# A change to a kernel

A Trainium2 kernel in Tile for eight cores. Each change is traced through the code before it is run; then its result is given, and at the end why.

## The inputs

From the reference program:

~~~python
D_MODEL = 1024
BATCH = 1
SEQ = 512
DEPTH = 1
CTX_LEN = 256
GRID_W = 64
W_R = 1280
H_R = 5
BW = W_R // H_R
LRU_C = 8.0
CONV_R = 4
CONV_R_LEFT = 2
W_G = 1024
H_G = 8
GC = W_G // H_G
CHUNK = 128
D_FF = 2816
N_MOD = 6
EPS = 1e-6
OFF_RX = 0
OFF_RG = OFF_RX + W_R
OFF_U = OFF_RG + W_R
OFF_V = OFF_U + W_G
OFF_GR = OFF_V + W_G
OFF_GG = OFF_GR + D_MODEL
N_IN = OFF_GG + D_MODEL
kernel_name = "hybrid_rglru_gmlp_convffn_diffusion_block"
_first_inputs = setup_float32
_narrow_inputs = setup_float32
~~~

The reference program's inputs, by name, type and shape, before any split over the cores:

~~~text
x: bfloat16 [1, 512, 1024]
c: bfloat16 [1, 1024]
ctx: bfloat16 [1, 256, 1024]
c_ctx: bfloat16 [1024]
w_mod: bfloat16 [1, 1024, 6144]
b_mod: bfloat16 [1, 6144]
g_norm1: bfloat16 [1, 1024]
w_in: bfloat16 [1, 1024, 6656]
conv_w: bfloat16 [1, 4, 1280]
conv_b: bfloat16 [1, 1280]
lru_lam: bfloat16 [1, 2, 1280]
lru_wa: bfloat16 [1, 2, 5, 256, 256]
lru_ba: bfloat16 [1, 2, 1280]
lru_wx: bfloat16 [1, 2, 5, 256, 256]
lru_bx: bfloat16 [1, 2, 1280]
g_v: bfloat16 [1, 1024]
w_s: bfloat16 [1, 8, 128, 128]
b_s: bfloat16 [1, 128, 8]
w_pr: bfloat16 [1, 1280, 1024]
w_pg: bfloat16 [1, 1024, 1024]
w_out: bfloat16 [1, 1024, 1024]
g_norm2: bfloat16 [1, 1024]
w_up: bfloat16 [1, 1024, 5632]
ffn_conv_w: bfloat16 [1, 3, 3, 2816]
ffn_conv_b: bfloat16 [1, 2816]
w_down: bfloat16 [1, 2816, 1024]
g_final: bfloat16 [1024]
~~~

## The kernel

This version passes the check below. Lines that stand in the diff are not repeated here, as marked.

~~~python
from concourse import mybir
import concourse.bass as bass
from concourse.masks import make_identity
BF = mybir.dt.bfloat16
F32 = mybir.dt.float32
AF = mybir.ActivationFunctionType
OP = mybir.AluOpType
ET = mybir.EngineType
GROUP = [list(range(8))]
HEAD_SRC = [0, 2, 4, 5, 7]
EPS = 1e-6
NLE = "natural_log_exp_and_others"
UORD = (0, 2, 1, 3)
def input_shard_spec():
    return {}
def kernel(tc, ins, outs):
    nc = tc.nc
    out = outs[0]
    V, S, G, T, SY = nc.vector, nc.scalar, nc.gpsimd, nc.tensor, nc.sync
    def send(dst, src, name, **kw):
        with tc.collective(replica_groups=GROUP, shared_outs=[dst], sems=1) as cc:
            (recv,) = cc.sems
            n = cc.remote_dma_broadcast_einops(dst, src, remote_sem=recv, **kw)
            cc.wait_inc(recv, n, acquire=[dst])
    with (tc.sbuf_pool(name="sb", bufs=1) as sb, tc.psum_pool(name="ps", bufs=1) as ps,
          tc.manual_schedule(engines={ET.SP, ET.Activation, ET.PE, ET.DVE, ET.Pool})):
# ... lines 27 to 39 stand in the diff
        ident = t([128, 128], BF, "ident")
        r8 = lambda v: v.rearrange("(k p) -> k p", p=128)
        S.dma_start(out=crow[0:8, :], in_=r8(ins["c"][0]))
        S.dma_start(out=crow[8:16, :], in_=r8(ins["c_ctx"]))
        S.dma_start(out=rows[0:48, :], in_=r8(ins["b_mod"][0]))
        S.dma_start(out=rows[48:56, :], in_=r8(ins["g_norm1"][0]))
        S.preload_act_table_set(NLE)
        def index(eng):
            p = eng.snap(eng.partition_id(), min_val=0, max_val=7)
            h = nc.s_assert_within(eng.snap((p * 5) >> 3), 0, 4, skip_runtime_bounds_check_because="core index is below 8")
            return p, h
        pid, head = index(SY)
        make_identity(nc, ident[:])
        pidg, headg = index(G)
        lrow = t([11, 256], BF, "lrow")
        frow = t([10, 352], BF, "frow")
        bsrow = t([1, 128], BF, "bsrow")
        wsq = t([128, 128], BF, "wsq")
        hs_ = bass.ds(headg * 256, 256)
        G.dma_start(out=lrow[0:4, :], in_=ins["conv_w"][0][:, hs_])
        G.dma_start(out=lrow[4:5, :], in_=ins["conv_b"][0:1, hs_])
        G.dma_start(out=lrow[5:7, :], in_=ins["lru_lam"][0][:, hs_])
        G.dma_start(out=lrow[7:9, :], in_=ins["lru_ba"][0][:, hs_])
        G.dma_start(out=lrow[9:11, :], in_=ins["lru_bx"][0][:, hs_])
        wmA = t([128, 8, 256], BF, "wmA", "W4")
        wmB = t([128, 8, 512], BF, "wmB", "W8")
        xc = t([128, 6, 1024], BF, "xc", "X12")
        xo = t([64, 1024], BF, "xo")
        wr = t([128, 8, 1024], BF, "wr", "W16")
        wa = t([128, 2, 2, 256], BF, "wa")
        wx = t([128, 2, 2, 256], BF, "wx")
        wpr = t([128, 10, 1024], BF, "wpr", "W20")
        wpg = t([128, 8, 1024], BF, "wpg", "P16")
        wmod = ins["w_mod"][0].rearrange("(k p) n -> p k n", p=128)
        win = ins["w_in"][0].rearrange("(k p) n -> p k n", p=128)
        for k in range(0, 8, 4):
            SY.dma_start(out=wmA[:, k:k + 4, :], in_=wmod[:, k:k + 4, bass.ds(pid * 256, 256)])
        for i in range(4):
            SY.dma_start(out=xc[:, 2 + i, :], in_=ins["x"][0][i * 128:(i + 1) * 128, :])
        onesb = t([128, 128], BF, "onesb")
# ... lines 80 to 85 stand in the diff
        for i in range(2):
            V.memset(pxp[i][:], 0.0)
        def warm(n, mov):
            p = bank("warm")
            for j in range(n):
                T.matmul(p[:], onesb[:], mov, start=(j == 0), stop=(j == n - 1))
        pc = bankb("pc")
        T.transpose(pc[:, 0:16], crow[:], ident[0:16, 0:16])
        e1 = t([128, 16], F32, "e1")
        S.activation(e1[:], pc[:, 0:16], AF.Exp, scale=-1.0)
        V.tensor_scalar(e1[:], e1[:], 1.0, None, OP.add)
        V.reciprocal(e1[:], e1[:])
        sc = t([128, 2, 8], BF, "sc")
        V.tensor_tensor(sc[:].rearrange("p a b -> p (a b)"), pc[:, 0:16], e1[:], OP.mult)
        def modcol(dst, w, blk, ncol):
            for k in range(8):
                T.matmul(dst, w[:, k, blk * 128:(blk + 1) * 128], sc[:, 0:ncol, k], start=(k == 0), stop=(k == 7))
        pm = bank("pm")
        for m in range(2):
            modcol(pm[:, 2 * m:2 * m + 2], wmA, m, 2)
        mA = t([128, 4], F32, "mA")
        V.tensor_copy(mA[:], pm[:, 0:4])
        V.tensor_copy(wr[:, 0, 0:1], mA[:, 0:1])
        gA = t([128, 16, 2], F32, "gA")
        send(gA[:].rearrange("p (r j) c -> p r (j c)", j=2), mA[:], "gA", repeat="R p f -> S p R f")
        prow = bankb("prow")
        T.transpose(prow[:, 0:56], rows[:], ident[0:56, 0:56])
        for i in range(2):
            T.transpose(prow[:, 64 + 12 * i:75 + 12 * i], lrow[:, i * 128:(i + 1) * 128], ident[0:11, 0:11])
        cols = t([128, 73], F32, "cols")
        lcol = t([128, 2, 12], F32, "lcol")
        warm(8, pxp[0][:, 0:512])
        G.dma_start(out=rows2[0:8, :], in_=r8(ins["g_norm2"][0]))
        G.dma_start(out=rows2[8:16, :], in_=r8(ins["g_final"]))
        G.dma_start(out=rows2[16:17, :], in_=ins["g_v"][0:1, bass.ds(pidg * 128, 128)])
        G.dma_start(out=frow[0:9, :], in_=ins["ffn_conv_w"][0].rearrange("a b c -> (a b) c")[:, bass.ds(pidg * 352, 352)])
        G.dma_start(out=frow[9:10, :], in_=ins["ffn_conv_b"][0:1, bass.ds(pidg * 352, 352)])
        G.dma_start(out=wsq[:], in_=ins["w_s"][0][bass.ds(pidg, 1)].rearrange("o a b -> (o a) b"))
        G.dma_start(out=bsrow[:], in_=ins["b_s"][0][:, bass.ds(pidg, 1)].rearrange("a o -> o a"), allow_slow_non_contiguous=True)
        gpad = [t([128, 10, 66], BF, f"gpad{i}") for i in range(3)]
        for i in range(3):
            G.memset(gpad[i][:], 0.0)
        for k in range(0, 8, 4):
            SY.dma_start(out=wr[:, k:k + 4, 0:256], in_=win[:, k:k + 4, bass.ds(head * 256, 256)])
        for i in range(2):
            SY.dma_start(out=xc[:, i, :], in_=ins["ctx"][0][i * 128:(i + 1) * 128, :])
        for k in range(0, 8, 4):
            SY.dma_start(out=wr[:, k:k + 4, 512:640], in_=win[:, k:k + 4, bass.ds(pid * 128 + 3584, 128)])
        for d in range(2):
            SY.dma_start(out=wa[:, d], in_=ins["lru_wa"][0][d, bass.ds(head, 1)].rearrange("o (k p) j -> p (o k) j", p=128))
            SY.dma_start(out=wx[:, d], in_=ins["lru_wx"][0][d, bass.ds(head, 1)].rearrange("o (k p) j -> p (o k) j", p=128))
        for k in range(0, 8, 4):
            SY.dma_start(out=wr[:, k:k + 4, 640:768], in_=win[:, k:k + 4, bass.ds(pid * 128 + 2560, 128)])
        SY.dma_start(out=xo[:], in_=ins["x"][0][bass.ds(pid * 64, 64), :])
        for k in range(0, 8, 4):
            SY.dma_start(out=wr[:, k:k + 4, 768:1024], in_=win[:, k:k + 4, bass.ds(pid * 256 + 4608, 256)])
        for k in range(0, 8, 4):
            SY.dma_start(out=wr[:, k:k + 4, 256:512], in_=win[:, k:k + 4, bass.ds(head * 256 + 1280, 256)])
        for k in range(0, 8, 2):
            SY.dma_start(out=wmB[:, k:k + 2, :], in_=wmod[:, k:k + 2, bass.ds(pid * 512 + 2048, 512)])
        for k in range(8):
            SY.dma_start(out=wpg[:, k, :], in_=ins["w_pg"][0][k * 128:(k + 1) * 128, :])
        for k in range(10):
            SY.dma_start(out=wpr[:, k, :], in_=ins["w_pr"][0][k * 128:(k + 1) * 128, :])
        ss = t([128, 6], F32, "ss")
        rs1 = t([128, 6], F32, "rs1")
        xs = t([128, 6, 1024], BF, "xs", "X16")
        def square(i, eng):
            if eng is S:
                S.activation(xs[:, i, :], xc[:, i, :], AF.Square, accum_out=ss[:, i:i + 1])
            else:
                V.scalar_tensor_tensor(xs[:, i, :], xc[:, i, :], 1.0, xc[:, i, :], OP.mult, OP.mult, accum_out=ss[:, i:i + 1])
        def rstd(i):
            s = slice(i, i + 2)
            S.activation(rs1[:, s], ss[:, s], AF.Ln, scale=1.0 / 1024, bias=epst[:])
            S.activation(rs1[:, s], rs1[:, s], AF.Exp, scale=-0.5)
        def scale(i):
            V.tensor_scalar(xs[:, i, :], xc[:, i, :], rs1[:, i:i + 1], None, OP.mult)
        square(2, S)
        square(3, V)
        rstd(2)
        square(4, S)
        V.tensor_copy(cols[:, 0:56], prow[:, 0:56])
        V.tensor_copy(lcol[:, :, 0:11], prow[:, 64:88].rearrange("p (a b) -> p a b", a=2)[:, :, 0:11])
        square(5, V)
        scale(2)
        scale(3)
        rstd(4)
        cdiag = t([128, 8, 128], BF, "cdiag")
        for j in range(4):
            for i in range(2):
                G.tensor_scalar(cdiag[:, 2 * j + i, :], ident[:], lcol[:, i, j:j + 1], None, OP.mult)
# ... lines 178 to 184 stand in the diff
        s1 = t([128, 2, 8], F32, "s1")
        V.tensor_tensor(gA[:], gA[:], cols[:, 0:16].unsqueeze(2).to_broadcast([128, 16, 2]), OP.add)
        for c in range(2):
            V.scalar_tensor_tensor(s1[:, c, :], gA[:, 8:16, c], 1.0, cols[:, 48:56], OP.add, OP.mult)
        def evac_x(k):
            dst, src = hT[:, k, 256:768], phx[k // 2][:, k % 2, :]
            if (k // 2) % 2 == 0:
                S.activation(dst, src, AF.Identity, scale=s1[:, 0, k:k + 1], bias=gA[:, k, 0:1])
            else:
                V.tensor_scalar(dst, src, s1[:, 0, k:k + 1], gA[:, k, 0:1], OP.mult, OP.add)
        square(0, S)
        KO = (0, 2, 1, 3, 4, 6, 5, 7)
        for k in KO:
            evac_x(k)
        square(1, V)
        rstd(0)
        scale(0)
        scale(1)
        prx = [bank(f"prx{i}") for i in range(2)]
        for n, k in enumerate(KO):
            for i in range(2):
                T.matmul(prx[i][:], wr[:, k, i * 128:(i + 1) * 128], hT[:, k, 256:768], start=(n == 0), stop=(n == 7))
        phc = [ps.tile([128, 4, 256], BF, name=f"phc{j}", tag="big", bufs=2) for j in range(2)]
        for i in range(2):
            for k in range(8):
                T.transpose(phc[k // 4][:, k % 4, i * 128:(i + 1) * 128], xs[:, i, k * 128:(k + 1) * 128], ident[:])
        S.copy(pxp[0][:, 261:773], prx[0][:])
        V.tensor_copy(pxp[1][:, 261:773], prx[1][:])
        for k in (0, 4, 1, 5, 2, 6, 3, 7):
            dst, src = hT[:, k, 0:256], phc[k // 4][:, k % 4, :]
            if k < 4:
                S.activation(dst, src, AF.Identity, scale=s1[:, 1, k:k + 1], bias=gA[:, k, 1:2])
            else:
                V.tensor_scalar(dst, src, s1[:, 1, k:k + 1], gA[:, k, 1:2], OP.mult, OP.add)
        xr = [t([128, 1024], BF, f"xr{i}") for i in range(2)]
        pcx = []
        for i in range(2):
            p = bank(f"pcx{i}")
# ... lines 223 to 229 stand in the diff
        sp = t([128, 2, 2], F32, "sp")
        ab = t([128, 2, 2], F32, "ab")
        S.activation(ab[:], lcol[:, :, 5:7], AF.Abs)
        S.activation(ab[:], ab[:], AF.Exp, scale=-1.0)
        S.activation(ab[:], ab[:], AF.Ln, bias=1.0)
        V.tensor_scalar(sp[:], lcol[:, :, 5:7], -1.0, 0.0, OP.mult, OP.max)
        V.tensor_tensor(sp[:], sp[:], ab[:], OP.add)
        V.tensor_scalar(sp[:], sp[:], -4.0, None, OP.mult)
        hb = t([128, 2, 4], F32, "hb")
# ... lines 239 to 298 stand in the diff
                pp[nm] = p = big("pg" + nm)
                for (o, a, n) in (((512, 256, 512),) if d == 0 else ((0, 256, 512),)):
                    for k in range(2):
                        T.matmul(p[:, o:o + n], w[:, d, k, i * 128:(i + 1) * 128], xr[k][:, a:a + n], start=(k == 0), stop=(k == 1))
            for nm, w in (("r", wa), ("i", wx)):
                p = pp[nm]
                full = p[:, 256:1024] if d == 0 else p[:, 0:768]
                for (o, a, n) in (((256, 0, 256),) if d == 0 else ((512, 768, 256),)):
                    for k in range(2):
                        T.matmul(p[:, o:o + n], w[:, d, k, i * 128:(i + 1) * 128], xr[k][:, a:a + n], start=(k == 0), stop=(k == 1))
                if nm == "r":
                    S.activation(aall[:, u, :], full, AF.Tanh, scale=0.5, bias=hb[:, i, d:d + 1])
                else:
                    gi[u] = t([128, 768], BF, f"gi{u}")
# ... lines 313 to 398 stand in the diff
        wup = t([128, 8, 2, 352], BF, "wup", "X12")
        wu = ins["w_up"][0].rearrange("(k p) (g n) -> p k g n", p=128, g=2)
        for k in range(0, 8, 2):
            for g in range(2):
                SY.dma_start(out=wup[:, k:k + 2, g, :], in_=wu[:, k:k + 2, g, bass.ds(pid * 352, 352)])
        for k in range(8):
            SY.dma_start(out=wout[:, k, :], in_=ins["w_out"][0][k * 128:(k + 1) * 128, :])
        wd0 = t([128, 8, 1024], BF, "wd0", "W16")
        wd1 = t([128, 6, 1024], BF, "wd1", "W12")
        wd2 = t([128, 6, 1024], BF, "wd2", "A12")
        wd3 = t([128, 4, 1024], BF, "wd3", "W8")
        wdt = {}
        for r in range(8):
            wdt[0, r] = wd0[:, r, :]
            wdt[1, r] = wd1[:, r, :] if r < 6 else wd3[:, r - 6, :]
            wdt[2, r] = wd2[:, r, :] if r < 6 else wd3[:, r - 4, :]
        def loaddown(i):
            n = 128 if i < 2 else 96
            for r in range(8):
                SY.dma_start(out=wdt[i, r][0:n, :], in_=ins["w_down"][0][r * 352 + i * 128:r * 352 + i * 128 + n, :])
        def hold(i, src):
# ... lines 420 to 447 stand in the diff
                bb = 4 * h + b
                for k in range(8):
                    T.matmul(po[:, b * 64:(b + 1) * 64], wout[:, k, bb * 128:(bb + 1) * 128], mm[:, k, :], start=(k == 0), stop=(k == 7))
            for b in range(4):
                bb = 4 * h + b
                V.scalar_tensor_tensor(x1[:, bb, :], po[:, b * 64:(b + 1) * 64], m2h[:, bb:bb + 1], x1[:, bb, :], OP.mult, OP.add)
            S.activation(sq[:, 4 * h:4 * h + 4, :], x1[:, 4 * h:4 * h + 4, :], AF.Square)
        for k in range(8):
            T.matmul(pss[:, 0:64], onesb[:], sq[:, k, :], start=(k == 0), stop=(k == 7))
        r2 = t([128, 64], F32, "r2")
        S.activation(r2[:], pss[:, 0:64], AF.Ln, scale=1.0 / 1024, bias=epst[:])
        S.activation(r2[:], r2[:], AF.Exp, scale=-0.5)
        h2o = t([128, 8, 64], BF, "h2o")
        h2 = [t([128, 8, 4, 64], BF, f"h2{h}", "W20" if h == 0 else "h2b") for h in range(2)]
        for h in range(2):
            hh = slice(4 * h, 4 * h + 4)
            V.tensor_tensor(mg[:, hh, :], x1[:, hh, :], r2[:].unsqueeze(1).to_broadcast([128, 4, 64]), OP.mult)
            for k in range(4 * h, 4 * h + 4):
                if k % 4 >= 2:
                    S.activation(h2o[:, k, :], mg[:, k, :], AF.Identity, scale=s2[:, k:k + 1], bias=gB[:, 8 + k:9 + k])
                else:
                    V.tensor_scalar(h2o[:, k, :], mg[:, k, :], s2[:, k:k + 1], gB[:, 8 + k:9 + k], OP.mult, OP.add)
        S.preload_act_table(AF.Gelu_apprx_tanh)
        with tc.collective(replica_groups=GROUP, shared_outs=[h2[0][:], h2[1][:]], sems=2) as cc:
            ns = []
            for h in range(2):
                ns.append(cc.remote_dma_broadcast_einops(h2[h][:].rearrange("p r k f -> p r (k f)"), h2o[:, 4 * h:4 * h + 4, :].rearrange("p k f -> p (k f)"),
                                                         remote_sem=cc.sems[h], repeat="R p f -> S p R f"))
            for h in range(2):
                cc.wait_inc(cc.sems[h], ns[h], acquire=[h2[h][:]])
        warm(10, h2o[:].rearrange("p a b -> p (a b)"))
        hold(1, h2[1][0:96, 0, 0, 0:1])
        hold(2, h2[1][0:96, 0, 0, 0:1])
        loaddown(1)
        loaddown(2)
        N3 = (128, 128, 96)
        pfg = [bank(f"pfg{i}") for i in range(3)]
        def upmm(p, g, i, ks):
# ... lines 486 to 525 stand in the diff
        for i in range(3):
            n = N3[i]
            for b in range(8):
                for r in range(8):
                    T.matmul(z[:, b * 64:(b + 1) * 64], wdt[i, r][0:n, b * 128:(b + 1) * 128], rC[i][0:n, r, :],
                             start=(i == 0 and b == 0 and r == 0), stop=(i == 2 and b == 7 and r == 7))
        x2 = t([128, 512], BF, "x2")
        sq2 = t([128, 512], BF, "sq3", "sq")
        pt = big("pt")
        for k in range(8):
            c = slice(k * 64, k * 64 + 64)
# ... lines 537 to 543 stand in the diff
            T.matmul(pt[0:64, k * 128:(k + 1) * 128], x2[:, k * 64:(k + 1) * 64], gfd[:, k, :], start=True, stop=True)
        r3 = t([64, 1], F32, "r3")
        S.activation(r3[:], ps3[0:64, 0:1], AF.Ln, scale=1.0 / 1024, bias=epst[0:64, :])
        S.activation(r3[:], r3[:], AF.Exp, scale=-0.5)
        yo = t([64, 1024], BF, "yo", "yl")
        ya = t([64, 2, 8, 512], BF, "ya", "P16")
        ov = out[0].rearrange("(r t) (h d) -> t h r d", t=64, h=2)
        S.activation(yo[:, 0:512], pt[0:64, 0:512], AF.Identity, scale=r3[:])
        V.tensor_scalar(yo[:, 512:1024], pt[0:64, 512:1024], r3[:], None, OP.mult)
        for h in range(2):
            send(ya[:, h], yo[:, h * 512:(h + 1) * 512], "ya", repeat="R p f -> S p R f")
            for r in range(0, 8, 4):
                SY.dma_start(out=ov[:, h, r:r + 4, :], in_=ya[:, h, r:r + 4, :])
~~~

## The check

Each version is built for the chip and then run in the instruction-level simulator with its race detector on. The run must end, and the outputs must be finite and agree with the reference within bounds. A version can fail by a data race, a semaphore race, a deadlock, NaN or inf, wrong values, a read of memory that it has not written, or a refusal by the build. The simulator fills memory that was never written with NaN and refuses most reads of bytes that still belong to an earlier tile. Tile gives a tile its slot at its first write; tiles of one tag take their slots in the order in which the code first writes them, while other ready work may be reordered; a deadlock over slots is found when the kernel is built.

## Change 1, to the kernel above

~~~diff
--- before.py
+++ after.py
@@ -27,13 +27,13 @@
         def t(shape, dt, name, tag=None):
             return sb.tile(shape, dt, name=name, tag=tag or name)
         def bank(name):
-            return ps.tile([128, 512], F32, name=name, tag="one", bufs=4)
+            return ps.tile([128, 512], F32, name=name, tag="one", bufs=3)
         def bankb(name):
-            return ps.tile([128, 1024], BF, name=name, tag="one", bufs=4)
+            return ps.tile([128, 1024], BF, name=name, tag="aux", bufs=1)
+        def aux(name):
+            return ps.tile([128, 512], F32, name=name, tag="aux", bufs=1)
         def big(name):
             return ps.tile([128, 1024], F32, name=name, tag="big", bufs=2)
-        def bigb(name):
-            return ps.tile([128, 2048], BF, name=name, tag="big", bufs=2)
         crow = t([16, 128], BF, "crow")
         rows = t([56, 128], BF, "rows")
         rows2 = t([17, 128], BF, "rows2")
@@ -80,6 +80,8 @@
         V.memset(onesb[:], 1.0)
         epst = t([128, 1], F32, "epst")
         V.memset(epst[:], EPS)
+        eps4 = t([128, 1], F32, "eps4")
+        V.memset(eps4[:], 4 * EPS)
         qt = t([128, 1], F32, "qt")
         V.memset(qt[:], 0.25)
         pxp = [t([128, 776], BF, f"pxp{i}") for i in range(2)]
@@ -178,7 +180,7 @@
         scale(4)
         scale(5)
         hT = t([128, 8, 768], BF, "hT", "W12")
-        phx = [ps.tile([128, 2, 512], BF, name=f"phx{j}", tag="big" if j % 2 else "one", bufs=2 if j % 2 else 4) for j in range(4)]
+        phx = [ps.tile([128, 2, 512], BF, name=f"phx{j}", tag="big" if j % 2 else "one", bufs=2 if j % 2 else 3) for j in range(4)]
         for i in range(4):
             for k in range(8):
                 T.transpose(phx[k // 2][:, k % 2, i * 128:(i + 1) * 128], xs[:, 2 + i, k * 128:(k + 1) * 128], ident[:])
@@ -223,7 +225,7 @@
             for j in range(4):
                 T.matmul(p[:], cdiag[:, 2 * j + i, :], pxp[i][:, 259 + j:771 + j], start=(j == 0), stop=(j == 3))
             pcx.append(p)
-        prc = [bank(f"prc{i}") for i in range(2)]
+        prc = [big(f"prc{i}") for i in range(2)]
         for i in range(2):
             for k in range(8):
                 T.matmul(prc[i][:, 0:256], wr[:, k, i * 128:(i + 1) * 128], hT[:, k, 0:256], start=(k == 0), stop=(k == 7))
@@ -239,60 +241,51 @@
         V.tensor_scalar(hb[:], lcol[:, :, 7:11], 0.5, None, OP.mult)
         S.activation(xr[0][:, 256:768], pcx[0][:], AF.Identity, bias=lcol[:, 0, 4:5])
         V.tensor_scalar(xr[1][:, 256:768], pcx[1][:], lcol[:, 1, 4:5], None, OP.add)
+        S.preload_act_table_set("exp_and_others")
         pv = bank("pv")
-        for n in range(4):
+        def vmm(n):
             for k in range(8):
                 T.matmul(pv[:, n * 128:(n + 1) * 128], hT[:, k, 256 + n * 128:384 + n * 128], wr[:, k, 512:640], start=(k == 0), stop=(k == 7))
-        S.preload_act_table(AF.Gelu_apprx_tanh)
+        vmm(0)
+        vmm(1)
         S.copy(pxp[0][:, 2:258], prc[0][:, 0:256])
         V.tensor_copy(pxp[1][:, 2:258], prc[1][:, 0:256])
-        pcc = [bank(f"pcc{i}") for i in range(2)]
-        pf = bankb("pf")
-        for i in range(3):
-            n = 128 if i < 2 else 96
-            T.transpose(pf[0:n, i * 10:i * 10 + 10], frow[:, i * 128:i * 128 + n], ident[0:10, 0:10])
-        T.transpose(pf[:, 128:256], wsq[:], ident[:])
-        T.transpose(pf[:, 256:273], rows2[:], ident[0:17, 0:17])
-        for k in range(8):
-            T.transpose(pf[:, 512 + k * 64:576 + k * 64], xo[:, k * 128:(k + 1) * 128], ident[0:64, 0:64])
+        pcc = [big(f"pcc{i}") for i in range(2)]
         for i in range(2):
             for j in range(4):
                 T.matmul(pcc[i][:, 0:256], cdiag[:, 2 * j + i, :], pxp[i][:, j:j + 256], start=(j == 0), stop=(j == 3))
+        vmm(2)
+        vmm(3)
+        for i in range(2):
+            V.tensor_scalar(xr[i][:, 0:256], pcc[i][:, 0:256], lcol[:, i, 4:5], None, OP.add)
+        for i in range(2):
+            V.tensor_copy(xr[i][:, 768:1024], xr[i][:, 0:256])
+        vq = t([128, 512], F32, "vq", "yl")
+        vt = t([128, 512], F32, "vt", "rgel")
         vg = t([128, 4, 128], BF, "vg")
-        S.activation(vg[:].rearrange("p a b -> p (a b)"), pv[:], AF.Gelu_apprx_tanh)
-        S.preload_act_table_set("exp_and_others")
-        for i in range(2):
-            V.tensor_scalar(xr[i][:, 0:256], pcc[i][:, 0:256], lcol[:, i, 4:5], None, OP.add)
-        for i in range(2):
-            V.tensor_copy(xr[i][:, 768:1024], xr[i][:, 0:256])
-        vsq = t([128, 4, 128], BF, "vsq", "sq")
-        V.tensor_tensor(vsq[:], vg[:], vg[:], OP.mult)
+        vgf = vg[:].rearrange("p a b -> p (a b)")
+        def vgelu():
+            S.activation(vq[:], pv[:], AF.Square, scale=0.044715 ** 0.5)
+            V.scalar_tensor_tensor(vt[:], vq[:], 1.0, pv[:], OP.add, OP.mult)
+            S.activation(vt[:], vt[:], AF.Tanh, scale=0.7978845608028654)
+            V.scalar_tensor_tensor(vgf, vt[:], 1.0, pv[:], OP.add, OP.mult)
+            vsq = t([128, 4, 128], BF, "vsq", "sq")
+            V.tensor_tensor(vsq[:], vg[:], vg[:], OP.mult)
+            V.tensor_reduce(vss[:], vsq[:], mybir.AxisListType.X, OP.add)
+            send(vssg[:], vss[:], "vss", repeat="R p f -> S p R f")
         vss = t([128, 4], F32, "vss")
-        V.tensor_reduce(vss[:], vsq[:], mybir.AxisListType.X, OP.add)
         vssg = t([128, 8, 4], F32, "vssg")
-        send(vssg[:], vss[:], "vss", repeat="R p f -> S p R f")
         aall = t([128, 4, 768], F32, "aall", "A12")
         gi, a2 = {}, {}
         a2all = t([128, 4, 768], F32, "a2all", "X16")
         fcol = t([128, 3, 10], F32, "fcol")
-        fdiag = t([128, 27, 128], BF, "fdiag")
+        fdiag = t([128, 9, 128], BF, "fdiag")
         gfd = t([128, 8, 128], BF, "gfd")
-        for i in range(3):
-            n = 128 if i < 2 else 96
-            V.tensor_copy(fcol[0:n, i, :], pf[0:n, i * 10:i * 10 + 10])
-        V.tensor_copy(cols[:, 56:73], pf[:, 256:273])
-        wsT = t([128, 128], BF, "wsT")
-        V.tensor_copy(wsT[:], pf[:, 128:256])
-        x1 = t([128, 8, 64], F32, "x1")
-        V.tensor_copy(x1[:].rearrange("p a b -> p (a b)"), pf[:, 512:1024])
-        for i in range(2):
-            n = 128 if i < 2 else 96
-            for j in range(9):
-                G.tensor_scalar(fdiag[0:n, i * 9 + j, 0:n], ident[0:n, 0:n], fcol[0:n, i, j:j + 1], None, OP.mult)
         def xmm(p, o):
             for k in range(8):
                 T.matmul(p, wr[:, k, o:o + 128], hT[:, k, 256:768], start=(k == 0), stop=(k == 7))
-        for n_, u in enumerate(UORD):
+        mt = {}
+        def gates(u, between=None):
             d, i = u // 2, u % 2
             pp = {}
             for nm, w in (("r", wa), ("i", wx)):
@@ -313,86 +306,115 @@
                     S.activation(gi[u][:], full, AF.Tanh, scale=0.5, bias=hb[:, i, 2 + d:3 + d])
                     x0 = 0 if d == 0 else 256
                     V.scalar_tensor_tensor(gi[u][:], gi[u][:], 1.0, xr[i][:, x0:x0 + 768], OP.add, OP.mult)
+            if between:
+                between()
             S.activation(aall[:, u, :], aall[:, u, :], AF.Exp, scale=sp[:, i, d:d + 1], bias=sp[:, i, d:d + 1])
             a2[u] = a2all[:, u, :]
             V.tensor_tensor(a2[u], aall[:, u, :], aall[:, u, :], OP.mult)
-            if n_ == 1:
-                pu = bank("pu")
-                xmm(pu[:], 640)
-        S.preload_act_table(AF.Sqrt)
-        pbs = bank("pbs")
-        T.matmul(pbs[:, 0:128], onesb[0:1, :], bsrow[:], start=True, stop=True)
-        bsb = t([128, 128], BF, "bsb")
-        V.tensor_copy(bsb[:], pbs[:, 0:128])
-        pm2 = bank("pm2")
-        for m in range(4):
-            modcol(pm2[:, m:m + 1], wmB, m, 1)
-        mB = t([128, 4], F32, "mB")
-        V.tensor_copy(mB[:], pm2[:, 0:4])
-        gB = t([128, 32], F32, "gB")
-        send(gB[:].rearrange("p (r j) -> p r j", j=4), mB[:], "gB", repeat="R p f -> S p R f")
-        pgt = [bank(f"pgate{j}") for j in range(2)]
-        for j in range(2):
-            xmm(pgt[j][:], 768 + 128 * j)
-        prg = [big(f"prg{i}") for i in range(2)]
-        for i in range(2):
-            xmm(prg[i][:, 0:512], 256 + 128 * i)
-        vr = t([128, 4], F32, "vr")
-        V.tensor_reduce(vr[:], vssg[:].rearrange("p r f -> p f r"), mybir.AxisListType.X, OP.add)
-        mt, hs = {}, {}
-        for n, u in enumerate(UORD):
-            mt[u] = t([128, 768], BF, f"m{u}", f"m{n}")
+        def root(u):
+            mt[u] = t([128, 768], BF, f"m{u}", f"m{UORD.index(u)}")
             S.activation(mt[u][:], a2[u], AF.Sqrt, scale=-0.25, bias=qt[:])
-            if n == 0:
-                S.activation(vr[:], vr[:], AF.Sqrt, scale=1.0 / 1024, bias=epst[:])
-        S.preload_act_table(AF.Gelu_apprx_tanh)
-        sA = t([128, 8, 3, 64], BF, "sA")
-        sB = t([128, 8, 2, 64], BF, "sB")
-        ug = t([128, 512], BF, "ug")
-        yg = t([128, 4, 128], BF, "yg")
-        S.activation(ug[:], pu[:], AF.Gelu_apprx_tanh)
-        for j in range(2):
-            S.activation(sA[:, :, j, :], pgt[j][:].rearrange("p (s f) -> p s f", s=8), AF.Tanh, scale=0.5)
-        rgel = t([128, 2, 512], BF, "rgel")
-        for i in range(2):
-            S.activation(rgel[:, i, :], prg[i][:, 0:512], AF.Gelu_apprx_tanh)
-        S.preload_act_table_set(NLE)
-        yl = t([128, 2, 512], BF, "yl")
-        s2 = t([128, 8], F32, "s2")
-        m2h = t([128, 8], F32, "m2h")
-        for n_, u in enumerate(UORD):
+        def scan(u):
             V.tensor_tensor(gi[u][:], gi[u][:], mt[u][:], OP.mult)
             hs[u] = t([128, 768], BF, f"hs{u}")
             if u < 2:
                 V.tensor_tensor_scan(hs[u][:], aall[:, u, :], gi[u][:], 0.0, OP.mult, OP.add)
             else:
                 V.tensor_tensor_scan(hs[u][:, ::-1], aall[:, u, ::-1], gi[u][:, ::-1], 0.0, OP.mult, OP.add)
-            if n_ == 0:
-                V.reciprocal(vr[:], vr[:])
-                for n in range(4):
-                    G.tensor_scalar(vg[:, n, :], vg[:, n, :], vr[:, n:n + 1], None, OP.mult)
-                psx = bank("psx")
-                for n in range(4):
-                    T.matmul(psx[:, n * 128:(n + 1) * 128], vg[:, n, :], wsT[:], start=True, stop=True)
-                S.activation(yg[:].rearrange("p a b -> p (a b)"), psx[:], AF.Identity, scale=cols[:, 72:73])
-            elif n_ == 2:
-                V.tensor_tensor(yg[:], yg[:], bsb[:].unsqueeze(1).to_broadcast([128, 4, 128]), OP.add)
-                V.tensor_tensor(sA[:, :, 2, :], yg[:].rearrange("p a (s f) -> p (a s) f", f=64), ug[:].rearrange("p (s f) -> p s f", s=8), OP.mult)
-                V.tensor_tensor(gB[:], gB[:], cols[:, 16:48], OP.add)
-                V.scalar_tensor_tensor(s2[:], gB[:, 16:24], 1.0, cols[:, 56:64], OP.add, OP.mult)
-                V.tensor_scalar(m2h[:], gB[:, 0:8], 0.5, None, OP.mult)
-                rA = t([128, 8, 3, 64], BF, "rA", "W4")
-                send(rA[:], sA[:], "rA", rearrange="R p S a f -> S p R a f")
-            else:
-                i = n_ // 2
-                E = G if i == 0 else V
-                E.tensor_tensor(yl[:, i, :], hs[i][:, 256:768], hs[2 + i][:, 0:512], OP.add)
-                E.tensor_tensor(sB[:, :, i, :], yl[:, i, :].rearrange("p (s f) -> p s f", s=8), rgel[:, i, :].rearrange("p (s f) -> p s f", s=8), OP.mult)
+        def y_r(i, E):
+            E.tensor_tensor(yl[:, i, :], hs[i][:, 256:768], hs[2 + i][:, 0:512], OP.add)
+            E.tensor_tensor(sB[:, :, i, :], yl[:, i, :].rearrange("p (s f) -> p s f", s=8), rgel[:, i, :].rearrange("p (s f) -> p s f", s=8), OP.mult)
+        hs = {}
+        sA = t([128, 8, 3, 64], BF, "sA")
+        sB = t([128, 8, 2, 64], BF, "sB")
+        ug = t([128, 512], BF, "ug")
+        yg = t([128, 4, 128], BF, "yg")
+        s2 = t([128, 8], F32, "s2")
+        m2h = t([128, 8], F32, "m2h")
+        vr = t([128, 4], F32, "vr")
+        gates(0, vgelu)
+        gates(2)
+        pu = bank("pu")
+        xmm(pu[:], 640)
+        pf = bankb("pf")
+        for i in range(3):
+            n = 128 if i < 2 else 96
+            T.transpose(pf[0:n, i * 10:i * 10 + 10], frow[:, i * 128:i * 128 + n], ident[0:10, 0:10])
+        T.transpose(pf[:, 128:256], wsq[:], ident[:])
+        T.transpose(pf[:, 256:273], rows2[:], ident[0:17, 0:17])
+        for k in range(8):
+            T.transpose(pf[:, 512 + k * 64:576 + k * 64], xo[:, k * 128:(k + 1) * 128], ident[0:64, 0:64])
+        for i in range(2):
+            for j in range(4):
+                T.matmul(pcc[i][:, 0:256], cdiag[:, 2 * j + i, :], pxp[i][:, j:j + 256], start=(j == 0), stop=(j == 3))
+        for i in range(3):
+            n = 128 if i < 2 else 96
+            V.tensor_copy(fcol[0:n, i, :], pf[0:n, i * 10:i * 10 + 10])
+        V.tensor_copy(cols[:, 56:73], pf[:, 256:273])
+        wsT = t([128, 128], BF, "wsT")
+        V.tensor_copy(wsT[:], pf[:, 128:256])
+        x1 = t([128, 8, 64], F32, "x1")
+        V.tensor_copy(x1[:].rearrange("p a b -> p (a b)"), pf[:, 512:1024])
+        S.preload_act_table(AF.Sqrt)
+        root(0)
+        root(2)
+        V.tensor_reduce(vr[:], vssg[:].rearrange("p r f -> p f r"), mybir.AxisListType.X, OP.add)
+        S.activation(vr[:], vr[:], AF.Sqrt, scale=1.0 / 1024, bias=eps4[:])
+        S.preload_act_table_set("exp_and_others")
+        V.reciprocal(vr[:], vr[:])
+        for n in range(4):
+            G.tensor_scalar(vg[:, n, :], vg[:, n, :], vr[:, n:n + 1], None, OP.mult)
+        scan(0)
+        pm2 = aux("pm2")
+        for m in range(4):
+            modcol(pm2[:, m:m + 1], wmB, m, 1)
+        T.matmul(pm2[:, 128:256], onesb[0:1, :], bsrow[:], start=True, stop=True)
+        mB = t([128, 4], F32, "mB")
+        V.tensor_copy(mB[:], pm2[:, 0:4])
+        bsb = t([128, 128], BF, "bsb")
+        V.tensor_copy(bsb[:], pm2[:, 128:256])
+        gB = t([128, 32], F32, "gB")
+        send(gB[:].rearrange("p (r j) -> p r j", j=4), mB[:], "gB", repeat="R p f -> S p R f")
+        pgt = [bank(f"pgate{j}") for j in range(2)]
+        xmm(pgt[0][:], 768)
+        gates(1)
+        scan(2)
+        gates(3)
+        xmm(pgt[1][:], 896)
+        psx = aux("psx")
+        for n in range(4):
+            T.matmul(psx[:, n * 128:(n + 1) * 128], vg[:, n, :], wsT[:], start=True, stop=True)
+        prg = [big(f"prg{i}") for i in range(2)]
+        for i in range(2):
+            xmm(prg[i][:, 0:512], 256 + 128 * i)
+        S.preload_act_table(AF.Sqrt)
+        root(1)
+        root(3)
+        S.preload_act_table(AF.Gelu_apprx_tanh)
+        rgel = t([128, 2, 512], BF, "rgel2", "rgel")
+        yl = t([128, 2, 512], BF, "yl2", "yl")
+        S.activation(ug[:], pu[:], AF.Gelu_apprx_tanh)
+        S.activation(yg[:].rearrange("p a b -> p (a b)"), psx[:], AF.Identity, scale=cols[:, 72:73])
+        for i in range(2):
+            S.activation(rgel[:, i, :], prg[i][:, 0:512], AF.Gelu_apprx_tanh)
+        for j in range(2):
+            S.activation(sA[:, :, j, :], pgt[j][:].rearrange("p (s f) -> p s f", s=8), AF.Tanh, scale=0.5)
+        S.preload_act_table_set(NLE)
+        scan(1)
+        y_r(0, G)
+        scan(3)
+        y_r(1, V)
         rB = t([128, 8, 2, 64], BF, "rB", "xr0")
         send(rB[:], sB[:], "rB", rearrange="R p S a f -> S p R a f")
-        n = 96
+        V.tensor_tensor(yg[:], yg[:], bsb[:].unsqueeze(1).to_broadcast([128, 4, 128]), OP.add)
+        V.tensor_tensor(sA[:, :, 2, :], yg[:].rearrange("p a (s f) -> p (a s) f", f=64), ug[:].rearrange("p (s f) -> p s f", s=8), OP.mult)
+        rA = t([128, 8, 3, 64], BF, "rA", "W4")
+        send(rA[:], sA[:], "rA", rearrange="R p S a f -> S p R a f")
+        V.tensor_tensor(gB[:], gB[:], cols[:, 16:48], OP.add)
+        V.scalar_tensor_tensor(s2[:], gB[:, 16:24], 1.0, cols[:, 56:64], OP.add, OP.mult)
+        V.tensor_scalar(m2h[:], gB[:, 0:8], 0.5, None, OP.mult)
         for j in range(9):
-            G.tensor_scalar(fdiag[0:n, 18 + j, 0:n], ident[0:n, 0:n], fcol[0:n, 2, j:j + 1], None, OP.mult)
+            G.tensor_scalar(fdiag[:, j, :], ident[:], fcol[:, 0, j:j + 1], None, OP.mult)
         for j in range(8):
             G.tensor_scalar(gfd[:, j, :], ident[:], cols[:, 64 + j:65 + j], None, OP.mult)
         wout = t([128, 8, 1024], BF, "wout", "X16")
@@ -420,28 +442,28 @@
             for r in range(8):
                 V.tensor_copy(wdt[i, r][0:96, 0:1], src)
         b3 = lambda p: p[:].rearrange("p (a b) -> p a b", a=8)
-        ppg = bank("ppg")
-        for b in range(8):
-            for r in range(8):
-                T.matmul(ppg[:, b * 64:(b + 1) * 64], wpg[:, r, b * 128:(b + 1) * 128], rA[:, r, 2, :], start=(r == 0), stop=(r == 7))
         mg = t([128, 8, 64], F32, "mg")
         g4 = lambda a: a.rearrange("p (r j) f -> p r j f", j=2)
-        V.scalar_tensor_tensor(g4(mg[:]), rA[:, 4:8, 0:2, :], 1.0, g4(b3(ppg)), OP.add, OP.mult)
         mr = t([128, 8, 64], F32, "mr", "cdiag")
         mm = t([128, 8, 64], BF, "mm")
+        ppr = bank("ppr")
+        for b in range(8):
+            for k in range(10):
+                T.matmul(ppr[:, b * 64:(b + 1) * 64], wpr[:, k, b * 128:(b + 1) * 128], rB[:, HEAD_SRC[k // 2], k % 2, :], start=(k == 0), stop=(k == 9))
+        V.scalar_tensor_tensor(g4(mr[:]), rA[:, 0:4, 0:2, :], 1.0, g4(b3(ppr)), OP.add, OP.mult)
         for h in range(2):
-            ppr = bank("ppr")
+            ppg = bank("ppg")
             for b in range(4):
                 bb = 4 * h + b
-                for k in range(10):
-                    T.matmul(ppr[:, b * 64:(b + 1) * 64], wpr[:, k, bb * 128:(bb + 1) * 128], rB[:, HEAD_SRC[k // 2], k % 2, :], start=(k == 0), stop=(k == 9))
+                for r in range(8):
+                    T.matmul(ppg[:, b * 64:(b + 1) * 64], wpg[:, r, bb * 128:(bb + 1) * 128], rA[:, r, 2, :], start=(r == 0), stop=(r == 7))
             hh = slice(4 * h, 4 * h + 4)
-            V.scalar_tensor_tensor(g4(mr[:, hh, :]), rA[:, 2 * h:2 * h + 2, 0:2, :], 1.0, ppr[:, 0:256].rearrange("p (r j f) -> p r j f", r=2, j=2), OP.add, OP.mult)
+            V.scalar_tensor_tensor(g4(mg[:, hh, :]), rA[:, 4 + 2 * h:6 + 2 * h, 0:2, :], 1.0, ppg[:, 0:256].rearrange("p (r j f) -> p r j f", r=2, j=2), OP.add, OP.mult)
             V.tensor_tensor(mm[:, hh, :], mg[:, hh, :], mr[:, hh, :], OP.add)
         hold(0, rB[0:96, 0, 0, 0:1])
         loaddown(0)
         sq = t([128, 8, 64], BF, "sq2", "sq")
-        pss = bank("pss")
+        pss = aux("pss")
         for h in range(2):
             po = big("po")
             for b in range(4):
@@ -486,40 +508,54 @@
             n = N3[i]
             for k in ks:
                 T.matmul(p[0:n, :], wup[:, k, g, i * 128:i * 128 + n], h2[k // 4][:, :, k % 4, :], start=(k == 0), stop=(k == 7))
-        for i in range(3):
+        for i in (1, 2, 0):
             upmm(pfg[i], 0, i, range(4))
-        for i in range(3):
+        for i in (1, 2, 0):
             upmm(pfg[i], 0, i, range(4, 8))
             n = N3[i]
-            V.tensor_copy(gpad[i][0:n, 1:9, 1:65], pfg[i][0:n, :].rearrange("p (a b) -> p a b", a=8))
+            S.copy(gpad[i][0:n, 1:9, 1:65], pfg[i][0:n, :].rearrange("p (a b) -> p a b", a=8))
         rC = [t([128, 8, 64], BF, f"rC{i}") for i in range(3)]
         z = None
-        def conv(i):
+        def gel(i, src):
+            n = N3[i]
+            gl = t([128, 512], BF, f"gl{i}", f"m{i}")
+            S.activation(gl[0:n, :], src, AF.Gelu_apprx_tanh, bias=fcol[0:n, i, 9:10])
+            return gl
+        def convpe(i):
             n = N3[i]
             p = big("pfc")
             for j in range(9):
                 a, b = j // 3, j % 3
-                T.matmul(p[0:n, 0:512], fdiag[0:n, i * 9 + j, 0:n], gpad[i][0:n, a:a + 8, b:b + 64], start=(j == 0), stop=(j == 8))
-            gl = t([128, 512], BF, f"gl{i}", f"m{i}")
-            S.activation(gl[0:n, :], p[0:n, 0:512], AF.Gelu_apprx_tanh, bias=fcol[0:n, i, 9:10])
-            return gl
+                T.matmul(p[0:n, 0:512], fdiag[0:n, j, 0:n], gpad[i][0:n, a:a + 8, b:b + 64], start=(j == 0), stop=(j == 8))
+            return gel(i, p[0:n, 0:512])
+        def convdve(i):
+            n = N3[i]
+            acc = t([128, 8, 64], F32, f"acc{i}", f"gi{i}")
+            for j in range(9):
+                a, b = j // 3, j % 3
+                src = gpad[i][0:n, a:a + 8, b:b + 64]
+                if j == 0:
+                    V.tensor_scalar(acc[0:n], src, fcol[0:n, i, j:j + 1], None, OP.mult)
+                else:
+                    V.scalar_tensor_tensor(acc[0:n], src, fcol[0:n, i, j:j + 1], acc[0:n], OP.mult, OP.add)
+            return gel(i, acc[0:n].rearrange("p a b -> p (a b)"))
         def up(i):
-            p = bank("pfu")
-            upmm(p, 1, i, range(8))
-            return p
+            p = big("pfu")
+            upmm(p[:, 0:512], 1, i, range(8))
+            return p[:, 0:512]
         def combine(i, gl, pu_):
             n = N3[i]
             a = t([128, 8, 64], BF, f"act{i}")
             V.tensor_tensor(a[0:n].rearrange("p s f -> p (s f)"), pu_[0:n, :], gl[0:n, :], OP.mult)
             send(rC[i][0:n], a[0:n], f"rC{i}", rearrange="R p S f -> S p R f")
-        g0 = conv(0)
+        g0 = convpe(0)
+        g1 = convdve(1)
         u0 = up(0)
         combine(0, g0, u0)
-        g1 = conv(1)
         u1 = up(1)
         combine(1, g1, u1)
+        g2 = convdve(2)
         u2 = up(2)
-        g2 = conv(2)
         combine(2, g2, u2)
         S.preload_act_table_set(NLE)
         z = bank("z")
@@ -537,7 +573,7 @@
             V.scalar_tensor_tensor(x2[:, c], z[:, c], gB[:, 24 + k:25 + k], x1[:, k, :], OP.mult, OP.add)
             if k % 4 == 3:
                 S.activation(sq2[:, (k - 3) * 64:(k + 1) * 64], x2[:, (k - 3) * 64:(k + 1) * 64], AF.Square)
-        ps3 = bank("ps3")
+        ps3 = aux("ps3")
         for k in range(8):
             T.matmul(ps3[0:64, 0:1], sq2[:, k * 64:(k + 1) * 64], onesb[:, 0:1], start=(k == 0), stop=(k == 7))
         for k in range(8):
~~~

### Trace

1. Hunks in order.
- H1: `bank` becomes tag "one", bufs=3. `bankb` becomes tag "aux", bufs=1. `aux` is new and `bigb` goes.
- H2: adds `eps4`.
- H3: `phx` even tiles use "one" with 3 slots.
- H4: `prc` moves to `big`.
- H5: `pv` split into `vmm`. `pcc` moves to `big`. GELU is composed in `vgelu`, with `vq` (tag "yl") and `vt` (tag "rgel"). `fdiag` goes from 27 to 9 blocks. The gate loop becomes `gates(u, between)`.
- H6: gates, roots and scans are reordered, `pf` moves down, a second group of `pcc` matmuls appears after it, and `pm2`, `psx` use "aux".
- H7: `ppr` becomes one full bank, `ppg` two halves, `pss` uses "aux".
- H8: conv 0 on PE, conv 1 and 2 on DVE in `acc{i}` (tags gi1, gi2). `up` uses `big`.
- H9: `ps3` uses "aux".

2. PSUM total. "one" holds 3 x 2 KiB, "aux" 1 x 2 KiB, "big" 2 x 4 KiB per partition: 6 + 2 + 8 = 16 KiB. The Trainium skill's PSUM page gives 8 banks of 2 KiB, so it fits exactly. `phx` and `phc` hold 1024 BF elements, 2 KiB, within either slot size.

3. "aux" with one slot. First writes run `pc`, `prow`, `pf`, `pm2`, `psx`, `pss`, `ps3`. `pc` is last read by the `sc` multiply, which precedes `mA`. `prow` is read into `cols` and `lcol` long before `pf`. `pf` is read by the four kinds of copy ending at `x1`, and `pm2` is written only after them in the code. `pm2` is read into `mB` and `bsb` before `psx`. `psx` is read into `yg` before `pss`. No reader of an old holder stands behind a PE write of the next holder on the same queue. The tag closes.

4. `pm2` now shares one bank between `modcol` columns 0..3 and the bias row at 128:256. The start flag of the last matmul clears written-bits of the bank, not data. All four column groups have stopped by then, so columns 0..3 keep their sums. That closes.

5. "big" with two slots, by first write: `phx1`, `phx3`, `phc0`, `phc1`, `prc0`, `prc1`, `pcc0`, `pcc1`, then the gate tiles. `phx1`/`phx3` are read by `evac_x`; `phc` by the context evacuation. `prc0` waits for those readers, and its matmuls read `hT[:, k, 0:256]`, which they write anyway. `prc0` is read by `S.copy(pxp[0][:, 2:258], ...)`, `prc1` by the V copy. `pcc0` and `pcc1` then take the two slots, on the unchanged lines `T.matmul(pcc[i][:, 0:256], cdiag[:, 2 * j + i, :], pxp[i][:, j:j + 256], ...)`. Their results are read by `V.tensor_scalar(xr[i][:, 0:256], pcc[i][:, 0:256], ...)`. So far every wait points backwards.

6. First gate, `gates(0, vgelu)`: d = 0, i = 0. `pp[nm] = p = big("pgr")` is first written by `T.matmul(p[:, 512:1024], wa...)`. Both "big" slots are held by `pcc0` and `pcc1`, so this matmul must wait for one of them to be released. Is the `xr` read the last access? The code further on says otherwise. After `gates(2)`, `xmm(pu[:], 640)` and the `pf` transposes, H6 adds

`for i in range(2): for j in range(4): T.matmul(pcc[i][:, 0:256], cdiag[:, 2 * j + i, :], pxp[i][:, j:j + 256], start=(j == 0), stop=(j == 3))`

on the same names. No `pcc = [...]` stands between, so these are the same two tile objects as in step 5, not fresh tiles. Eight more accesses to `pcc0` and `pcc1` exist.

7. Consequence by hand. A tile's release depends on all its accessors. For `pcc0` the accessors are: 4 matmuls in the first block, one V read, 4 matmuls in the late block. For `pcc1` the same. The first "pgr" matmul of `gates(0)` needs a release of `pcc0`. That needs the late matmul i = 0, j = 3. The late matmul is on PE, behind the matmuls of `gates(0)`, `gates(2)`, `pu` and `pf`. PE is among `manual_schedule(engines={ET.SP, ET.Activation, ET.PE, ET.DVE, ET.Pool})`, so its instructions are kept in written order.

8. Could another "big" slot serve? bufs=2, and both holders have late accessors: i runs over 0 and 1. `pgi` needs the second slot and meets the same block with `pcc1`. Could PE run the late matmuls first? Even if reordering were allowed, the late block reads `pxp` and `cdiag`, both ready, so a free scheduler might hoist it; but PE is manually ordered here, and the skill's TensorE page says matmuls start and complete in program order. Nothing re-sorts the stream. The cycle is: "pgr" matmul waits for `pcc0` release; release waits for the late `pcc0` matmul; that waits in the PE queue behind the "pgr" matmul.

9. Could it instead end as a stale access? If slots were freed at the last access seen so far, the late matmul would write into bytes that belong to a gate tile. Releases are generated per tile over all its traced accessors before slots are assigned, so the slot is not given away while the late accessors remain. The slot wait therefore stays unsatisfied, and it is found when the kernel is built.

10. Remaining places. "one": `pv` is held until `vgelu`, and its three Square/STT reads sit inside `gates(0, between)`, ahead of `pu`; three slots serve `pv`, `pu`, `pgate0`, `pgate1` since `pv` is done by then. `vt` and `rgel2` are both 2048 bytes, `vq` and `yl2` also; `vt`'s last read is in `vgelu`, before `rgel2` is written. `vss`, `vssg` are assigned before `gates(0, vgelu)` calls the closure.

11. DVE operands. `V.scalar_tensor_tensor(vt[:], vq[:], 1.0, pv[:], ...)` has one PSUM tensor, `pv`; `vgf` the same. The PSUM page allows at most one. `convdve` reads `gpad`, `fcol` and `acc`, all SBUF from partition 0. `vg` is twice the GELU, since the half factor is dropped, so its mean square is 4 times larger; `eps4` is 4 x EPS, which keeps the normalised value. `fdiag` index is now `j`, 9 blocks, and only `convpe(0)` reads it, with n = 128. These close.

12. SBUF: `fdiag` shrinks by 18 x 256 = 4608 bytes; `acc1`, `acc2` enlarge gi1 and gi2 by 512 bytes each, `eps4` is small. No growth of concern.

13. Weighing. The duplicated `pcc` block leaves the two "big" slots held past the gate matmuls that need them, on the same ordered PE queue. It is certain on every schedule that keeps the PE order, and the build meets it before any value is computed. The forecast is a deadlock over slots. A stale-tile complaint is the lesser possibility.

Verdict before the run: it deadlocks (chance of passing: 4 in 100).

### Result

The version deadlocked.

~~~text
concourse.bass_interp.DeadlockException: Deadlock detected!
Tile pgr_492 (needed by I-493, InstMatmult from kernel.py::295) is waiting for a slot of tag 'big' of pool 'ps' (bufs=2); all of that tag's slots are held by pcc0_445, pcc1_446.
If the tiles on a line above must be live at the same time, raise bufs= for their tag or give some of them another tag.
Core 0, ins I-494, InstMatmult from kernel.py::295 deadlocked waiting for instruction I-493, InstMatmult from kernel.py::295 to start in instruction I-494
Core 0, ins I-496, InstMatmult from kernel.py::295 deadlocked waiting for instruction I-493, InstMatmult from kernel.py::295 to start in instruction I-496
Core 0, ins I-498, InstMatmult from kernel.py::301 deadlocked waiting for instruction I-497, InstMatmult from kernel.py::295 to start in instruction I-498
Core 0, ins I-498, InstMatmult from kernel.py::301 deadlocked waiting for instruction I-494, InstMatmult from kernel.py::295 to start in instruction I-498
Core 0, ins I-499, InstMatmult from kernel.py::301 deadlocked waiting for instruction I-498, InstMatmult from kernel.py::301 to start in instruction I-499
Core 0, ins I-500, InstActivation from kernel.py::303 deadlocked waiting for instruction I-499, InstMatmult from kernels/tile_ow
~~~

## Trying a fix

Steps 6 and 7 found it: pgr_492, first written by I-493 at line 295, needs a 'big' slot held by pcc0_445 or pcc1_446, both kept by the added late block. The cut message adds nothing more. Only that repeated group need go; the first already feeds `xr`.

~~~diff
--- before.py
+++ after.py
@@ -345,7 +345,4 @@
         for k in range(8):
             T.transpose(pf[:, 512 + k * 64:576 + k * 64], xo[:, k * 128:(k + 1) * 128], ident[0:64, 0:64])
-        for i in range(2):
-            for j in range(4):
-                T.matmul(pcc[i][:, 0:256], cdiag[:, 2 * j + i, :], pxp[i][:, j:j + 256], start=(j == 0), stop=(j == 3))
         for i in range(3):
             n = 128 if i < 2 else 96
~~~

With the late group gone, the last accesses to `pcc0` and `pcc1` are the two reads into `xr`, written before `gates(0, vgelu)`, so both slots free for `pgr` and `pgi`. Nothing reads the removed results. No tile or byte is added; PSUM stays at 16 KiB. The remaining risk is a second fault the build had not reached, in the single-slot "aux" tag, the reordered sends or the left-out lines. By hand those waits point backwards, so a pass is likely. Chance of passing: 86 in 100.

The patched version passed the check.

The run confirms that the late matmuls held both slots and that no second fault lay behind them for this check; the patched version was not run on a chip. The patch cures the fault and adds no order. It gives up only the repeated matmuls, whose results no printed line reads, and keeps the rest of the change. The other hunks passed together; none was tested alone.

## Why change 1 failed

The rule that decides the case is Tile's own: a tile's release depends on all its traced accessors, and a slot passes on only after that release. The message bears out its effect. Before the change the eight matmuls stood once, ahead of the `xr` reads, and `pcc` lay in tag `one` with 4 slots, apart from the gates' tag `big`.

On a chip. The build stops while the instructions are being ordered, so no program exists and nothing reaches a chip.

The trace in hindsight. The forecast was right, by the right cause. Steps 6, 7 and 9, which decide the case, hold. Recounted: 6 + 2 + 8 = 16 KiB of PSUM, eight late matmuls, 18 x 256 = 4608 bytes, 512 bytes of growth in `gi1` and in `gi2` for their `acc` tiles, 2048 bytes for `vt`, `rgel2`, `vq` and `yl2`.

The remark in step 8 that a free scheduler might hoist the late block is a guess that no run tested. The patched version differs from the failing one only by the late block, so its pass agrees with what steps 3, 4, 10, 11 and 12 close, taken together.

To carry over. When a change moves a block of instructions to another place, check that the old copy is gone: a later second copy on the same tile objects extends their life. For a tag with few slots, list every access to each holder up to the last, and compare it with the first write of the next tile that needs the slot. The wait cannot be met if that last access is ordered after that write, on one ordered engine or through waits between engines.
